# A change to a kernel

A Trainium2 kernel in raw Bass. Each change is traced through the code before it is run; then its result is given, and at the end why.

## The inputs

From the reference program:

~~~python
D_MODEL = 1024
BATCH = 1
SEQ = 512
DEPTH = 1
N_HEADS = 8
HEAD_DIM = 64
ATT_WIDTH = N_HEADS * HEAD_DIM
PATTERNS = ((128, 1), (512, 4), (2048, 16))
SSM_GROUPS = 16
SSM_GROUP_CH = 16
SSM_WIDTH = SSM_GROUPS * SSM_GROUP_CH
SSM_STATE = 64
D_FF = 2048
CONV_W = 3
IN_WIDTH = 3 * ATT_WIDTH + SSM_WIDTH + 2 * D_MODEL
EPS = 1e-6
NEG_INF = -1e30
DEPTH_2 = 2
MIX_WIDTH = D_MODEL
ATTN_HEADS = 8
ATTN_HEAD_DIM = 64
ATTN_DIM = ATTN_HEADS * ATTN_HEAD_DIM
CONV_DIM = D_MODEL // 4
CONV_WIDTH = 3
POOL_WINDOWS = (2, 4, 8, 16)
N_POOL_GROUPS = len(POOL_WINDOWS)
POOL_DIM = D_MODEL // 4
POOL_GD = POOL_DIM // N_POOL_GROUPS
D_FF_2 = 2816
Q_BLOCK = 128
RMS_EPS = 1e-6
SPLIT_SIZES = (ATTN_DIM, ATTN_DIM, ATTN_DIM, CONV_DIM, CONV_DIM, CONV_DIM, POOL_DIM)
IN_PROJ_WIDTH = sum(SPLIT_SIZES)
SPLIT_POINTS = tuple(int(v) for v in np.cumsum(SPLIT_SIZES)[:-1])
_drawn_inputs = setup_inputs
def setup_inputs(seed=0):
    out = dict(first_inputs(seed))
    for name, value in second_inputs(seed + 1).items():
        if name != "x":
            out[name + "_2"] = value
    return out
def setup_inputs(seed=0):
    import zlib
    import numpy as np
    out = dict(_drawn_inputs(seed))
    spreads = {}
    factors = {'g_mix': 8.0,
     'b_gate': 8.0,
     'a_re': 64.0,
     'a_im': 60.408,
     'log_dt': 64.0,
     'b_re': 64.0,
     'b_im': 64.0,
     'c_re': 64.0,
     'c_im': 64.0,
     'b_glu': 8.0,
     'g_ffn': 6.137,
     'b_conv': 8.0}
    for name, (base, spread) in spreads.items():
        noise = np.random.default_rng([zlib.crc32(name.encode()), seed]).standard_normal(out[name].shape)
        drawn = base * np.exp(spread * noise) if base else spread * noise
        out[name] = __import__('jax').numpy.asarray(drawn.astype(out[name].dtype))
    for name, factor in factors.items():
        out[name] = (out[name] * factor).astype(out[name].dtype)
    return out
~~~

## The kernel

This version passes the check below. Parts that the changes do not touch are left out, as marked.

~~~python
from collections import namedtuple
from contextlib import ExitStack
import concourse.bass as bass
from concourse import mybir
F32 = mybir.dt.float32
F32R = mybir.dt.float32r
ALU = mybir.AluOpType
ACT = mybir.ActivationFunctionType
P = 128
T = 512
D = 1024
DC = D // P
# ... lines 13 to 15 left out
TB = T // P
# ... lines 17 to 23 left out
HALF2 = 11
# ... lines 25 to 31 left out
MIX2_IN = 10
# ... lines 33 to 57 left out
NORMS = 3 * LAYERS + 1
# ... lines 59 to 64 left out
        self.eng, self.sem, self.at, self.calls = eng, sem, 0, 0
# ... lines 66 to 74 left out
def program(nc, d):
    ctx = ExitStack()
    with ctx:
        def sb(name, shape, dt=F32):
            return ctx.enter_context(nc.sbuf_tensor(name, shape, dt))
        def sem(name):
            return ctx.enter_context(nc.semaphore(name))
# ... lines 82 to 88 left out
        h_hi = sb("h_hi", [P, HALF2, T], F32R)
        h_lo = sb("h_lo", [P, HALF2 + 1, T], F32R)
# ... lines 91 to 118 left out
        f_sq, gf_sq, f_acc, cross, cross_acc, gf_acc = (slot(n) for n in range(6))
        root_f, inv_f, inv_u, scaled, gf_total, cross_total, grown = (
            slot(11)[:, 128 + 4 * n:132 + 4 * n] for n in range(7))
        totals = slot(11)[:, 144:144 + 2 * TB]
        x_sum = stat[:, 0:TB]
        root_x, inv_x = stat[:, 0:TB], stat[:, TB:2 * TB]
# ... lines 125 to 168 left out
        ada_row = [slot(20)[:, 0:2 * P], slot(20)[:, 2 * P:4 * P], slot(22)]
        gate_sum, shift_sum, gate2_sum = slot(20, 2), slot(18, 4), slot(24, 2)
        x_sq = slots(0, 8)
# ... lines 172 to 179 stand in the diff
        halves = (slice(0, T // 2), slice(T // 2, T))
        half_bank, half_rows = (unit_bank[1], unit_bank[0]), (stat_bank, mix[0])
        sum_bank = (mix[1], *score, unit_bank[0])
        root_last = out_bank[:, TB:2 * TB]
        carry = stat_bank
        x_ux = mix
        group_bank = (*unit_bank, score[1])
# ... lines 187 to 193 stand in the diff
        ada_loaded = [sem(f"ada_loaded{i}") for i in range(DC)]
        second_loaded = [sem(f"second_loaded{i}") for i in range(DC)]
        third_loaded = sem("third_loaded")
# ... lines 197 to 207 left out
        u_full, u_last, totals_ready = sem("u_full"), sem("u_last"), sem("totals_ready")
        x1_sums, x1_root, x1_inverse, x1_spread = (
            sem(n) for n in ("x1_sums", "x1_root", "x1_inverse", "x1_spread"))
        sums_ready, cross_ready, cross_sums, grown_ready, root_ready, inverse_ready, spread_ready, rstd_ready = (
            sem(n) for n in ("sums_ready", "cross_ready", "cross_sums", "grown_ready", "root_ready",
# ... lines 213 to 216 left out
        taken = [sem(f"taken{i}") for i in range(2)]
# ... lines 218 to 226 left out
        fsq_ready = sem("fsq_ready")
# ... lines 228 to 231 left out
        x_ready = sem("x_ready")
# ... lines 233 to 261 left out
            sem(n) for n in ("pool_in", "pool_done", "phi_ready", "conv2_ready", "chi_ready", "cat_ready"))
        vec_step, act_step = sem("vec_step"), sem("act_step")
        pool_step, turn_ready = sem("pool_step"), sem("turn_ready")
        vec_passed = sem("vec_passed")
# ... lines 266 to 271 stand in the diff
            at, n = TABS[name]
            return tabs[:, at + a:at + (n if b is None else b)]
        def as32(ap):
            return ap.bitcast(F32)
# ... lines 276 to 292 left out
        def _(sp_eng):
# ... lines 294 to 423 left out
            for c in (*POOL_SUMS, DC - 1):
                if c in POOL_SUMS:
                    e.wait_ge(x_summed, DC + POOL_SUMS.index(c) + 1)
                else:
                    e.wait_ge(x_ready, DC * (NORMS - 1) + 1)
# ... lines 429 to 431 left out
        def _(e):
# ... lines 433 to 483 left out
            e.sem_inc(turn_ready, 1)
# ... lines 485 to 492 left out
            def grow_x(r):
                e.wait_ge(totals_ready, r + 1)
# ... lines 495 to 497 left out
                if r == 0:
                    e.tensor_tensor(x_sum, scaled, inv_f, ALU.mult).then_inc(grown_ready, 1)
# ... lines 500 to 504 left out
                e.tensor_tensor(x_sum, x_sum, grown, ALU.add).then_inc(grown_ready, 1)
# ... lines 506 to 541 left out
        def _(e):
# ... lines 543 to 586 left out
            def keep_warm(n, bank=score[0]):
                for _ in range(n):
                    e.matmul(bank[:, 0:P], tab("ident"), tab("ident"), start=True, stop=True)
            def token_sums(sums, src, first=True, last=True, blocks=range(TB)):
                for b in blocks:
                    mm = e.matmul(sums[:, b:b + 1], src[:, b * P:(b + 1) * P], tab("ones", 0, 1),
                                  start=first and b == 0, stop=last and b == TB - 1)
                return mm
# ... lines 595 to 605 left out
            def third_high(p, c):
# ... lines 607 to 609 left out
                for w in (w_hi, w_lo):
                    e.matmul(unit_bank[0][:], w[:, 0, c * P:(c + 1) * P], u_hi[:, c, :],
                             start=c == 0 and w is w_hi, stop=False)
            def third_rest(p, early):
                for c in range(early):
                    e.matmul(unit_bank[0][:], w_hi[:, 0, c * P:(c + 1) * P], u_lo[:, c, :], start=False, stop=False)
# ... lines 616 to 639 left out
            def last_unit(r, p, n_k):
# ... lines 641 to 655 left out
                def sums(hf, src, first):
                    for b in (2 * hf, 2 * hf + 1):
                        mm = e.matmul(square_sum[:, b:b + 1], src[:, b * P:(b + 1) * P], tab("ones", 0, 1),
# ... lines 659 to 663 left out
                def sums_of_last(hf):
                    e.wait_ge(half_squared, hf + 1)
                    sums(hf, gf_sq, False).then_inc(half_summed, 1)
# ... lines 667 to 687 left out
                    e.matmul(sum_bank[n][:, halves[1]], tab("ident"), f[:, c, halves[1]], start=False,
                             stop=True).then_inc(x_joined, 1)
            def first_norm():
# ... lines 691 to 713 stand in the diff
            def h_chunk(h0):
                return lambda c: e.wait_ge(h_ready, h0 + c + 1)
            def down(p0, h0, n_k, pairs=DC // 2, joined=None):
# ... lines 717 to 720 left out
                if joined is not None:
                    p = p0 + looped
                    unit(p, 0, from_h, from_h_lo, range(n_k))
                    unit(p, 1, from_h, from_h_lo, range(n_k), bank=joined_bank, begin=joined == 0, end=joined == 1)
            def turn_v(free, free_at, src_sem, src_at, done):
                e.wait_ge(free, free_at)
                e.wait_ge(src_sem, src_at)
                for i in range(TB):
                    mm = e.transpose(out_bank[:, i * P:(i + 1) * P], vT_st[:, i * P:(i + 1) * P], tab("ident"))
                mm.then_inc(done, 1)
            def mixer2(l):
                pm = mix2(l)
                def values(j):
                    J = HEAD_PAIRS * l + j
                    e.wait_ge(v2_ready, J + 1)
                    e.wait_ge(a_ready, 8 * J + 2 * TB)
                    for i in range(TB):
                        for h in range(2):
                            rows = slice(HD * h, HD * h + HD)
                            mm = e.matmul(out_bank[rows, i * P:T], v_nat[:, i, rows],
                                          a_turned[h][:, i * T:(i + 1) * T - i * P], start=i == 0, stop=i == TB - 1)
                    mm.then_inc(pv2_done, 1)
                def head_pair(j):
                    J = HEAD_PAIRS * l + j
                    def z(h):
                        if h == 0:
                            for s in range(2):
                                e.wait_ge(taken[s], pm + 2 * j + 2)
                            e.wait_ge(qk_turned, 64 * (J + 1))
                        for n, b in enumerate(WIDEST_FIRST):
# ... lines 751 to 754 left out
                            if 2 * J + h:
                                e.wait_ge(a_ready, TB * (2 * J + h - 1) + n + 1)
                            e.matmul(z_bank[b][:, 0:(b + 1) * P], q[rows, b * P:(b + 1) * P], k[rows, 0:(b + 1) * P],
                                     start=True, stop=True).then_inc(z_done, 1)
                    def turn_logs(h):
                        for n, b in enumerate(WIDEST_FIRST):
                            e.wait_ge(log_a_ready, 8 * J + TB * h + n + 1)
# ... lines 762 to 765 left out
                    unit(pm + 2 * j + 1, 1, from_u, from_u_lo, range(DC // 2), signal="first", end=False)
# ... lines 767 to 769 left out
                    unit(pm + 2 * j + 1, 1, from_u, from_u_lo, range(DC // 2, DC), first=DC // 2, signal="last", begin=False)
                    in_unit(pm + 2 * j + 2, 0)
                    turn_logs(0)
                    turn_v(o2_taken, J + 1, taken[0], pm + 2 * j + 3, v2_turned)
                    z(1)
                    in_unit(pm + 2 * j + 2, 1)
                    in_unit(pm + 2 * j + 3, 0)
# ... lines 777 to 780 left out
                in_unit(pm + 2 * HEAD_PAIRS + 1, 1)
# ... lines 782 to 790 left out
                with e.Fori(0, DC // 2) as i:
                    unit(pm + MIX2_IN + i, 0, from_h, from_h_lo, EIGHT,
                         before=cat_chunk)
                    unit(pm + MIX2_IN + i, 1, from_h, from_h_lo, EIGHT)
                norm(3 * l + 2, ffn2(l, 1) + 1)
            def ada_part(half, k):
                e.wait_ge((second_loaded if half else ada_loaded)[k], 16)
                for q in range(4):
                    mm = e.matmul(out_bank[32 * q:32 * q + 32, 0:2 * P], c_act[:, k:k + 1].broadcast_to([P, 32]),
# ... lines 800 to 823 left out
            for k in EIGHT:
                ada_part(0, k)
                if k == 3:
                    e.wait_ge(x_added, 1)
                    token_sums(score[1][:, 0:TB], x_sq[:, 0, :]).then_inc(x0_sums, 1)
# ... lines 829 to 1021 left out
            for l in range(LAYERS):
                for s_ffn in range(2):
                    k_norm = 2 * s_ffn
                    for half in range(2):
# ... lines 1026 to 1030 left out
                        with e.Fori(2 - 2 * half, HALF2) as i:
# ... lines 1032 to 1035 left out
                        down(p0 + HALF2, 16 + 44 * l + 22 * s_ffn + HALF2 * half, HALF2, DC // 2 - last,
                             half if r < NORMS - 1 else None)
                    if last:
                        p = p0 + HALF2 + DC // 2 - 1
                        unit(p, 0, from_h, from_h_lo, range(HALF2))
                        last_unit(r, p, HALF2)
                    else:
                        norm(r, (ffn2(l + 1, 0) if s_ffn else mix2(l)) + 1)
# ... lines 1044 to 1046 left out
        def _(e):
# ... lines 1048 to 1050 left out
            def refill(p, s, n=D):
# ... lines 1052 to 1055 left out
                e.activation(w_hi[:, s, 0:n], raw[:, s, 0:n], ACT.Copy).then_inc(hi_ready, 1)
            def square(q, c):
                if c >= 2:
                    e.wait_ge(sq_used, DC * q + c - 1)
                e.activation(sq[:, c % 2, :], x[:, c, :], ACT.Square).then_inc(sq_ready, 1)
            def token_root(out, src):
                e.activation(out, src, ACT.Sqrt, bias=eps[:], scale=1.0 / D).then_inc(root_ready, 1)
            def f_squares(p, s, part, c, g):
                e.wait_ge(taken[s], p + 2)
                settled()
                fc = part[:, bass.ds(c, 1), :].rearrange("p a t -> p (a t)")
                e.activation(f_sq, fc, ACT.Square).then_inc(fsq_ready, 1)
                if g is not None:
                    e.activation(gf_sq, fc, ACT.Square, scale=g(c)).then_inc(fsq_ready, 1)
            def first_high(q, s):
                e.wait_ge(first_loaded[s], 16 * (q + 1))
                e.activation(first_hi[:, s, :], first_raw[:, s, :], ACT.Copy).then_inc(first_hi_ready, 1)
            def norm(r, p, part, g):
                ahead = r < NORMS - 1
                g = g if ahead else None
                def pair(i):
                    for s in range(2):
                        refill(p + i + 1, s, D if r in (2, 5) or r == 0 else RING)
                        f_squares(p + i, s, part, 2 * i + s, g)
# ... lines 1080 to 1088 left out
                f_squares(p, 0, part, DC - 2, g)
                if not ahead:
                    for hf, cs in enumerate(halves):
                        e.wait_ge(half_taken, hf + 1)
                        e.activation(gf_sq[:, cs], part[:, DC - 1, cs], ACT.Square).then_inc(half_squared, 1)
                        at = slice(2 * hf, 2 * hf + 2)
                        e.wait_ge(half_summed, hf + 1)
                        e.activation(root_last[:, at], square_sum[:, at], ACT.Sqrt, bias=eps[:],
                                     scale=1.0 / D).then_inc(half_root, 1)
# ... lines 1098 to 1101 left out
                    for n, c in enumerate(PE_SUMS):
                        e.wait_ge(x_joined, n + 1)
                        e.activation(x[:, c, halves[1]], sum_bank[n][:, halves[1]], ACT.Copy).then_inc(x_copied, 1)
                        if n:
                            store(n - 1)
                    store(len(PE_SUMS) - 1)
                    return
# ... lines 1109 to 1118 stand in the diff
                    e.activation(u_hi[:, c, :], x[:, c, :], ACT.Identity, scale=gain).then_inc(uhi_ready, 1)
# ... lines 1120 to 1126 stand in the diff
                        e.wait_ge(grown_ready, r + 1)
                        token_root(root_u, x_sum)
                refill(p + 1, 1)
                e.wait_ge(spread_ready, 2 * r + 2)
                e.activation(rstd[:], out_bank[:], ACT.Copy).then_inc(rstd_ready, 1)
            def first_norm(p):
                def high(p, s, c):
# ... lines 1134 to 1137 left out
                    e.activation(uc, xc, ACT.Identity, scale=final_gain[:, bass.ds(c, 1)]).then_inc(uhi_ready, 1)
                def squares(p, s, c):
                    high(p, s, c)
                    xc = x[:, bass.ds(c, 1), :].rearrange("p a t -> p (a t)")
                    e.activation(f_sq, xc, ACT.Square).then_inc(fsq_ready, 1)
                    e.activation(gf_sq, xc, ACT.Square, scale=col("g_final", c)).then_inc(fsq_ready, 1)
# ... lines 1144 to 1153 left out
                refill(p + 1, 0)
                squares(p, 0, DC - 2)
                squares(p, 1, DC - 1)
# ... lines 1157 to 1165 stand in the diff
            def post_gain(r):
                table, at = (cols, COLS["norm_g"][0]) if r % 3 == 2 else (half_g, 0)
                return lambda c: table[:, bass.ds(at + (2 * r - 1) * DC + c, 1)]
# ... lines 1169 to 1181 left out
            for c in range(DC):
                e.activation(x_sq[:, c, :], x[:, c, :], ACT.Square).then_inc(x_squared, 1)
            def take_row(used, m, row):
                e.wait_ge(ada_used, used)
                e.activation(ada_row[m], row, ACT.Copy).then_inc(row_ready, 1)
            e.wait_ge(x0_sums, 1)
            e.activation(root_x, score[1][:, 0:TB], ACT.Sqrt, bias=eps[:], scale=1.0 / D).then_inc(x0_root, 1)
            take_row(DC, 0, out_bank[:, 0:2 * P])
# ... lines 1190 to 1194 left out
            e.activation(third_hi[:], third_raw[:], ACT.Copy).then_inc(hi_ready, 1)
            for c in range(2, 4):
                shifted(0, c)
            take_row(2 * DC, 1, out_bank[:, 0:2 * P])
# ... lines 1199 to 1201 left out
            for s in range(2):
                e.wait_ge(unit_done, s + 1)
                e.activation(us[:, s, :].rearrange("p (s k) -> p s k", s=STRIDE),
                             unit_bank[s].rearrange("p (k s) -> p s k", s=STRIDE), ACT.Copy).then_inc(taken[s], 1)
            def stage_q(bank):
                e.activation(q_st, bank[:], ACT.Copy, scale=-ATT_SCALE).then_inc(taken[0], 1)
            refill(in_pair(0, 1), 0)
            stage_q(group_bank[2])
            for n, bank in enumerate((score[0], *mix, out_bank)):
                e.wait_ge(B_turned, n + 1)
                e.activation(slot(12 + n), bank[:], ACT.Copy).then_inc(B_ready, 1)
            def gate(s, g):
                settled()
                e.activation(gates[:, bass.ds(g, 1), :].rearrange("p a t -> p (a t)"), unit_bank[s][:],
                             ACT.Identity, bias=col("b_gate", g)).then_inc(taken[s], 1)
            def take_out(j):
                e.wait_ge(pv_done, j + 1)
                e.activation(h_hi[:, 7 + j, :], out_bank[:], ACT.Copy).then_inc(ohi_ready, 1)
            def heads(j):
                def exps(n):
# ... lines 1222 to 1224 left out
                    e.activation(nsc[:, h, 0:W], nsc[:, h, 0:W], ACT.Exp, bias=stat[:, n:n + 1],
                                 scale=-1.0).then_inc(p_ready, 1)
                def divide(n):
# ... lines 1228 to 1230 left out
                    e.activation(nsc[:, h, 0:W], nsc[:, h, 0:W], ACT.Identity,
                                 scale=stat[:, 16 + n:17 + n]).then_inc(p_scaled, 1)
                last = j == HEAD_PAIRS - 1
                refill(in_pair(j, 1), 1)
                e.activation(k_st, unit_bank[1][:], ACT.Copy).then_inc(taken[1], 1)
                refill(in_pair(j, 2), 0)
                e.activation(vT_st, unit_bank[0][:], ACT.Copy).then_inc(taken[0], 1)
                if j:
                    take_out(j - 1)
                else:
                    for n, bank in enumerate((*score, *mix)):
                        e.wait_ge(bu_done, n + 1)
                        e.activation(f[:, n, :], bank[:], ACT.Copy).then_inc(bu_ready, 1)
                for n, (p, s) in enumerate(((2, 1), (3, 0), (3, 1), (4, 0))):
# ... lines 1245 to 1247 left out
                    else:
                        e.wait_ge(s_done, 8 * j + 8)
                        stage_q(unit_bank[0])
                    if j == 1 and n in (1, 2):
                        e.wait_ge(k_done, n)
                        e.activation(K_small[0:32, 4 * n - 4:4 * n, :].rearrange("p i n -> p (i n)"),
                                     stat_bank[0:32, :], ACT.Copy).then_inc(k_taken, 1)
                    if last and n in (1, 2):
                        e.wait_ge(y_done, n)
                        e.activation(y_chunk[:, 4 * n - 4:4 * n, :].rearrange("p i k -> p (i k)"), stat_bank[:],
                                     ACT.Copy).then_inc(y_taken, 1)
# ... lines 1259 to 1275 left out
            for m in range(2):
                e.wait_ge(yy_ready, m + 1)
                e.activation(h_hi[:, 5 + m, :].rearrange("p (k s) -> p k s", s=STRIDE),
                             ssm_y[:, m, :].rearrange("p (s k) -> p k s", s=STRIDE), ACT.Copy).then_inc(yhi_ready, 1)
# ... lines 1280 to 1282 left out
            def merge(i, n):
# ... lines 1284 to 1287 left out
                for s in range(2):
# ... lines 1289 to 1291 left out
                    e.activation(u_hi[:, bass.ds(2 * i + s, 1), :].rearrange("p a t -> p (a t)"),
                                 out_bank[:], ACT.Copy).then_inc(mhi_ready, 1)
# ... lines 1294 to 1296 left out
            def squares_along(q, p0, refills):
# ... lines 1298 to 1307 left out
                for hf, cs in enumerate(halves):
# ... lines 1309 to 1312 left out
                    e.activation(sq[:, (DC - 1) % 2, cs], x[:, DC - 1, cs], ACT.Square).then_inc(x_half_squared, 1)
# ... lines 1314 to 1317 left out
            e.activation(root_f, square_sum, ACT.Sqrt, bias=eps[:], scale=1.0 / D).then_inc(x1_root, 1)
# ... lines 1319 to 1327 left out
            for half in range(2):
                p0 = FFN1 + half * FFN1_HALF
                def hidden1(i, first=False):
# ... lines 1331 to 1338 left out
                    e.activation(a_pad[:, 2:T + 2], banks[0][:], ACT.Copy).then_inc(first_taken if first else taken[0], 1)
# ... lines 1340 to 1347 left out
                    e.activation(h_hi[:, bass.ds(i, 1), :].rearrange("p a t -> p (a t)"), ffn_h,
                                 ACT.Copy).then_inc(hhi_ready, 1)
# ... lines 1350 to 1359 left out
            for l in range(LAYERS):
                for s_ffn in range(2):
                    e.preload_act_table_set("silu_and_others")
                    r = 3 * l + 2 * s_ffn + 1
                    for half in range(2):
                        p0 = ffn2(l, s_ffn, half)
                        h0 = 16 + 44 * l + 22 * s_ffn + HALF2 * half
                        def hidden(i, n, ahead=True):
# ... lines 1368 to 1377 left out
                            e.activation(h_hi[:, bass.ds(i, 1), :].rearrange("p a t -> p (a t)"), ffn_h,
                                         ACT.Copy).then_inc(hhi_ready, 1)
# ... lines 1380 to 1395 left out
                    pm = mix2(l)
                    e.preload_act_table_set("natural_log_exp_and_others")
                    refill(pm + 2, 0)
                    def take_out(j):
                        e.wait_ge(pv2_done, HEAD_PAIRS * l + j + 1)
                        settled()
                        e.activation(h_hi[:, j, :], out_bank[:], ACT.Copy).then_inc(ohi2_ready, 1)
                    for j in range(HEAD_PAIRS):
                        J = HEAD_PAIRS * l + j
                        def size(h, n):
                            b = WIDEST_FIRST[n]
                            W = (b + 1) * P
                            e.wait_ge(z_done, 8 * J + TB * h + n + 1)
                            e.activation(softp[:, b, 0:W], z_bank[b][:, 0:W], ACT.Abs).then_inc(act_step, 1)
                        def shrunk(h, n, step):
# ... lines 1411 to 1413 left out
                            e.activation(az, az, ACT.Exp, scale=-1.0).then_inc(act_step, 1)
# ... lines 1415 to 1432 left out
                        def weights(h):
                            if h == 0 and J:
                                e.wait_ge(pv2_done, J)
                            for n, b in enumerate(WIDEST_FIRST):
                                e.wait_ge(log_a_turned, 8 * J + TB * h + n + 1)
# ... lines 1438 to 1450 left out
                    for m in range(2):
                        e.wait_ge(conv2_ready, 2 * l + m + 1)
                        e.activation(h_hi[:, 4 + m, :], cx[:, 2 + m, :], ACT.Copy).then_inc(chi_ready, 1)
                    take_out(HEAD_PAIRS - 1)
                    for m in range(2):
                        e.wait_ge(pool_done, 2 * l + m + 1)
                        settled()
                        e.activation(h_hi[:, 6 + m, :], score[m][:], ACT.Identity,
                                     scale=col("pool_scale", 2 * l + m)).then_inc(phi_ready, 1)
# ... lines 1460 to 1463 left out
        def _(e):
# ... lines 1465 to 1468 left out
            def passed():
                e.sem_inc(vec_passed, 1)
            def flat(ap):
                return ap.rearrange("p a t -> p (a t)")
            for free in (*taken, o_taken, o2_taken):
                e.sem_inc(free, 1)
# ... lines 1475 to 1481 left out
            e.sem_inc(prep_ready, 1)
# ... lines 1483 to 1534 left out
            e.reciprocal(inv_x, root_x).then_inc(x0_inverse, 1)
# ... lines 1536 to 1591 left out
            def take_half(half):
# ... lines 1593 to 1600 left out
                e.sem_inc(mod_ready, 1)
# ... lines 1602 to 1620 left out
            e.sem_inc(B_padded, 1)
# ... lines 1622 to 1678 left out
            def split_out(j):
                e.wait_ge(ohi_ready, j + 1)
                e.tensor_tensor(h_lo[:, j, :], out_bank[:], as32(h_hi[:, 7 + j, :]), ALU.subtract).then_inc(o_taken, 1)
# ... lines 1682 to 1684 left out
            def heads(j):
# ... lines 1686 to 1692 left out
                def weigh(n):
# ... lines 1694 to 1698 left out
                    e.reciprocal(stat[:, 16 + n:17 + n], stat[:, 8 + n:9 + n]).then_inc(p_weighted, 1)
                def take_probs(n):
# ... lines 1701 to 1704 left out
                    e.tensor_copy(pT(h, b).rearrange("p i t -> p (i t)"), mix[h][:, 0:(b + 1) * P]).then_inc(
# ... lines 1706 to 1712 left out
                e.tensor_copy(v_nat.rearrange("p i d -> p (i d)"), out_bank[:]).then_inc(v_ready, 1)
                weigh(0)
                weigh(1)
                for n in range(0, 2 * TB, 2):
# ... lines 1717 to 1728 left out
                    if n >= 4 and j == 0:
                        grow(C_grown, STRIDE + 1, per_state("c_re"), per_state("c_im"), True, (n // 2 - 2,), (4, 6))
                        if n == 6:
                            e.sem_inc(C_ready, 1)
# ... lines 1733 to 1764 left out
            for i in range(DC // 2):
                for s in range(2):
# ... lines 1767 to 1772 left out
                    e.tensor_tensor(slot(25), unit_bank[s][:], g_att, ALU.mult).then_inc(taken[s], 1)
                    e.wait_ge(taken[s], p + 2)
                    e.tensor_tensor(out_bank[:], stat_bank[:], slot(25), ALU.add).then_inc(merged_ready, 1)
# ... lines 1776 to 1792 left out
            for k in range(DC):
                add_ada(k, 64, 2 * DC, ada_shift[k % 3], (*score, *mix), shift_sum)
                if k:
# ... lines 1796 to 1798 left out
                    e.sem_inc(sq_used, 1)
# ... lines 1800 to 1807 left out
            e.reciprocal(inv_f, root_f).then_inc(x1_inverse, 1)
            take_turned(4, 24, score[1])
            amplify(1, "g_ffn", 32)
            e.sem_inc(mod_ready, 1)
# ... lines 1812 to 1822 left out
            e.sem_inc(prep_ready, 1)
            for half in range(2):
                p0 = FFN1 + half * FFN1_HALF
                def hidden1(i, first=False):
# ... lines 1827 to 1842 left out
                    else:
                        e.wait_ge(unit_done, 2 * (p0 + i) + 2)
                        e.tensor_tensor(ffn_h, unit_bank[1][:], ffn_s, ALU.mult).then_inc(taken[1], 1)
# ... lines 1846 to 1850 left out
                if half == 0:
                    for i in range(1, HALF1):
                        for k in range(2 * i - 2, 2 * i if i <= DC // 2 else 2 * i - 2):
                            add_ada(k, 80, 6 * DC, ada_gate[:, k % 4, :], mix, gate2_sum)
                        hidden1(i)
                    take_reduced(4, out_bank, 40, DC)
# ... lines 1857 to 1862 left out
            def last_halves(g):
# ... lines 1864 to 1868 left out
                def inverse(hf):
                    at = slice(2 * hf, 2 * hf + 2)
                    e.wait_ge(half_root, hf + 1)
                    e.reciprocal(inv_f[:, at], root_last[:, at]).then_inc(half_inverse, 1)
                def scale(hf, c, out, done):
# ... lines 1874 to 1879 left out
                for c in range(DC):
# ... lines 1881 to 1884 left out
                    scale(0, c, f[:, c, halves[0]], f_scaled)
                e.wait_ge(half_spread, 2)
                for c in range(DC - 1):
                    scale(1, c, f[:, c, halves[1]], f_scaled if c in POOL_SUMS else t_ready)
                c, cs = DC - 1, halves[1]
                step(e.scalar_tensor_tensor(unit_bank[1][:, cs], f[:, c, cs], g(c), half_rows[1][:, cs], ALU.mult,
                                            ALU.mult))
                e.tensor_tensor(x[:, c, cs], unit_bank[1][:, cs], x[:, c, cs], ALU.add).then_inc(x_ready, 1)
            def norm(r, p, take, part, g, update):
                ahead, crossed = r < NORMS - 1, 0 < r < NORMS - 1
# ... lines 1895 to 1898 left out
                if crossed:
# ... lines 1900 to 1903 left out
                def add_gf(c, out):
                    e.wait_ge(fsq_ready, 2 * (DC * r + c) + 2)
                    step(e.tensor_tensor(out, gf_run, gf_sq, ALU.add))
                def cross_of(c, fc):
                    settled()
                    step(e.scalar_tensor_tensor(cross, row(x, c), g(c), fc, ALU.mult, ALU.mult))
                def add_cross(out):
                    step(e.tensor_tensor(out, cross_run, cross, ALU.add))
# ... lines 1912 to 1921 stand in the diff
                    if direct:
                        cross_of(c, unit_bank[s][:])
                    take(p, s, c)
                    if crossed and not direct:
                        e.wait_ge(taken[s], p + 2)
                        cross_of(c, row(f, c))
                    if crossed:
                        add_cross(cross_run)
                    e.wait_ge(fsq_ready, 2 * DC * r + (2 if ahead else 1) * c + 1)
# ... lines 1931 to 1933 left out
                    e.sem_inc(fsq_added, 1)
                with e.Fori(0, DC // 2 - 1) as i:
                    turn = step.enter(i, 2 * ((2 if crossed else 0) + 1 + ahead))
                    for s in range(2):
                        chunk(p + i, s, 2 * i + s)
                step.at = turn + (DC // 2 - 1) * 2 * ((2 if crossed else 0) + 1 + ahead)
                p = p + DC // 2 - 1
                chunk(p, 0, DC - 2, 2)
                if not ahead:
                    last_halves(g)
                    return
# ... lines 1945 to 1952 stand in the diff
                for c in range(DC):
                    update(c)
                    if c == 5:
                        e.wait_ge(root_ready, 2 * r + 2)
                        e.reciprocal(inv_u, root_u).then_inc(inverse_ready, 1)
# ... lines 1958 to 1962 left out
            def take_x(p, s, c):
                xc = flat(x[:, bass.ds(c, 1), :])
                e.scalar_tensor_tensor(xc, unit_bank[s][:], mod[:, bass.ds(40 + c, 1)], xc, ALU.mult,
                                       ALU.add).then_inc(taken[s], 1)
            def take_f(p, s, c):
                fc = flat(f[:, bass.ds(c, 1), :])
                e.tensor_tensor(fc, unit_bank[s][:], fc, ALU.add).then_inc(taken[s], 1)
            def take_new(p, s, c):
                settled()
                e.tensor_copy(flat(f[:, bass.ds(c, 1), :]), unit_bank[s][:]).then_inc(taken[s], 1)
            def first_norm(p):
# ... lines 1974 to 1977 left out
                def chunk(p, s, c, own=True, final=False):
# ... lines 1979 to 1985 left out
                    e.wait_ge(fsq_ready, 2 * c + 1)
                    step(e.tensor_tensor(f_acc if final else first_f_run, first_f_run, f_sq, ALU.add))
                    e.wait_ge(fsq_ready, 2 * c + 2)
                    step(e.tensor_tensor(gf_acc if final else first_gf_run, first_gf_run, gf_sq, ALU.add))
                    e.sem_inc(cross_ready if final else fsq_added, 1)
# ... lines 1991 to 1999 left out
                e.reciprocal(inv_f, root_f).then_inc(inverse_ready, 1)
                e.wait_ge(spread_ready, 1)
                for c in range(DC):
                    e.scalar_tensor_tensor(x[:, c, :], x[:, c, :], col("g_final", c), stat_bank[:], ALU.mult,
# ... lines 2004 to 2020 stand in the diff
                def f_out(p0, joined):
                    with e.Fori(0, DC // 2 - joined) as i:
                        for s in range(2):
                            e.wait_ge(unit_done, 2 * (p0 + i) + s + 1)
                            take_new(p0 + i, s, 2 * i + s)
                    if joined:
                        p = p0 + DC // 2 - 1
                        e.wait_ge(unit_done, 2 * p + 1)
                        take_new(p, 0, DC - 2)
                        e.wait_ge(unit_done, 2 * p + 2)
                        e.sem_inc(taken[1], 1)
                for s_ffn in range(2):
                    r = 3 * l + 2 * s_ffn + 1
                    for half in range(2):
                        p0 = ffn2(l, s_ffn, half)
                        h0 = 16 + 44 * l + 22 * s_ffn + HALF2 * half
                        def hidden(i, first=False):
                            p, banks = p0 + i, score if first else unit_bank
# ... lines 2039 to 2053 left out
                                            as32(flat(h_hi[:, bass.ds(i, 1), :])), ALU.subtract).then_inc(h_ready, 1)
                        if half == 0:
                            hidden(0, True)
                        with e.Fori(1 - half, HALF2) as i:
# ... lines 2058 to 2064 stand in the diff
                    A, B = padded[:, 0, :], padded[:, 1, :]
                    Z = 16
                    lower, upper = slice(0, 64), slice(64, P)
                    def trailing(dst, src, lag, rows=slice(0, P)):
# ... lines 2069 to 2089 left out
                    def take(p, s, out):
                        e.wait_ge(unit_done, 2 * p + s + 1)
                        e.tensor_tensor(out, unit_bank[s][:], rstd[:], ALU.mult).then_inc(taken[s], 1)
                    def take_q(j):
                        p = pm + 2 * j
                        e.wait_ge(unit_done, 2 * p + 1)
                        e.scalar_tensor_tensor(q_st, unit_bank[0][:], ATT_SCALE, rstd[:], ALU.mult,
                                               ALU.mult).then_inc(taken[0], 1)
                    def split_out(j):
                        e.wait_ge(ohi2_ready, HEAD_PAIRS * l + j + 1)
                        e.tensor_tensor(h_lo[:, j, :], out_bank[:], as32(h_hi[:, j, :]), ALU.subtract).then_inc(o2_taken, 1)
                    def head_pair(j):
                        J = HEAD_PAIRS * l + j
                        last = j == HEAD_PAIRS - 1
                        def keep(h, n):
                            b = WIDEST_FIRST[n]
                            at, W = 8 * J + TB * h + n + 1, (b + 1) * P
# ... lines 2107 to 2109 left out
                        def sum_kept(h, n):
                            b = WIDEST_FIRST[n]
                            at, W = 8 * J + TB * h + n + 1, (b + 1) * P
# ... lines 2113 to 2116 left out
                        def log_weight(h, n):
                            b = WIDEST_FIRST[n]
                            at, W = 8 * J + TB * h + n + 1, (b + 1) * P
# ... lines 2120 to 2137 left out
                        def take_k():
                            take(pm + 2 * j + 2, 1, f[:, HEAD_PAIRS + 1, :] if last else k_st)
# ... lines 2140 to 2142 left out
                        take(pm + 2 * j + 1, 1, f[:, j, :])
# ... lines 2144 to 2146 left out
                        e.tensor_copy(v_nat.rearrange("p i d -> p (i d)"), out_bank[:]).then_inc(v2_ready, 1)
                        if last:
                            take(pm + 2 * j + 2, 0, f[:, HEAD_PAIRS, :])
                        else:
                            e.wait_ge(z_done, 8 * J + 2 * TB)
# ... lines 2152 to 2155 left out
                        take(pm + 2 * j + 3, 0, f[:, HEAD_PAIRS + 2, :] if last else vT_st)
# ... lines 2157 to 2165 left out
                    take(pm + 1, 0, vT_st)
# ... lines 2167 to 2172 left out
                    take(pm + 2 * HEAD_PAIRS + 1, 1, f[:, HEAD_PAIRS + 3, :])
                    e.wait_ge(taken[1], pm + 2 * HEAD_PAIRS + 3)
# ... lines 2175 to 2179 left out
                                        ALU.subtract).then_inc(cat_ready, 1)
                    split_out(HEAD_PAIRS - 1)
                    for m in range(2):
# ... lines 2183 to 2189 stand in the diff
def _cols(v):
    return v.reshape(-1, P).T
def _layout(a):
# ... lines 2193 to 2244 left out
    for l in range(LAYERS):
        for s in range(2):
            pair = np.stack([_tiles(a["ffn_w_gate_2"][l, s]), _tiles(a["ffn_w_up_2"][l, s])], axis=1)
            gu.append(pair.reshape(4 * HALF2, P, D))
# ... lines 2249 to 2271 left out
~~~

## The check

Each version is built for the chip and then run in the instruction-level simulator with its race detector on. The run must end, and the outputs must be finite and agree with the reference within bounds. A version can fail by a data race, a semaphore race, a deadlock, NaN or inf, wrong values, a read of memory that it has not written, or a refusal by the build. The simulator fills memory that was never written with NaN and refuses most reads of bytes that still belong to an earlier tile.

## Change 1, to the kernel above

~~~diff
--- before.py
+++ after.py
@@ -172,8 +172,9 @@
         banks = [ctx.enter_context(nc.psum_tensor(n, [P, T], F32)) for n in
                  ("unit_bank0", "unit_bank1", "stat_bank", "score0", "score1", "mix0", "mix1", "out_bank")]
         unit_bank, stat_bank, score, mix, out_bank = banks[0:2], banks[2], banks[3:5], banks[5:7], banks[7]
-        square_sum, gf_sum, cross_sum = out_bank[:, 0:TB], mix[0][:, 0:TB], mix[0][:, TB:2 * TB]
-        root_u = mix[0][:, 3 * TB:4 * TB]
+        square_sum, gf_sum, cross_sum = (out_bank[:, n * TB:(n + 1) * TB] for n in (0, 1, 2))
+        root_u = out_bank[:, 3 * TB:4 * TB]
+        first_gf_sum, first_root_u = mix[0][:, 0:TB], mix[0][:, 3 * TB:4 * TB]
         f_run, gf_run, cross_run = score[0][:], score[1][:], mix[0][:]
         first_f_run, first_gf_run = mix[0][:], mix[1][:]
         z_bank = banks[3:7]
@@ -187,7 +188,8 @@
         joined_bank = mix[1]
         def last_bank(r):
             return unit_bank[1] if r % 3 == 2 else joined_bank
-        scaled_bank = (mix[1], unit_bank[1])
+        def scaled_bank(r):
+            return mix[0], (joined_bank if r % 3 == 2 else unit_bank[1])
         consts_loaded = sem("consts_loaded")
         x_loaded = sem("x_loaded")
         cols_loaded, masks_loaded = sem("cols_loaded"), sem("masks_loaded")
@@ -266,6 +268,7 @@
         out_stored = sem("out_stored")
         x_half_taken, x_half_squared = sem("x_half_taken"), sem("x_half_squared")
         f_scaled, x_summed = sem("f_scaled"), sem("x_summed")
+        last_kept = sem("last_kept")
         def col(name, i=0, n=1):
             return cols[:, bass.ds(COLS[name][0] + i, n)]
         def tab(name, a=0, b=None):
@@ -691,23 +694,21 @@
                 def sums():
                     e.wait_ge(cross_ready, 1)
                     token_sums(square_sum, f_acc).then_inc(sums_ready, 1)
-                    token_sums(gf_sum, gf_acc).then_inc(cross_sums, 1)
+                    token_sums(first_gf_sum, gf_acc).then_inc(cross_sums, 1)
                 first_units(FIRST_OF_NORM, {3: sums, 4: lambda: spread(1, inv_f, stat_bank),
                                             6: lambda: spread(2, inv_u, mix[1])})
             def norm(r, p):
                 e.wait_ge(fsq_added, (DC - 1) * (r + 1))
                 token_sums(square_sum, f_acc, last=False)
-                keep_warm(3)
                 e.wait_ge(fsq_ready, 2 * DC * r + 2 * (DC - 1) + 1)
                 token_sums(square_sum, f_sq, first=False).then_inc(sums_ready, 1)
-                keep_warm(3)
+                keep_warm(2)
                 spread(2 * r + 1, inv_f, stat_bank)
                 e.wait_ge(cross_ready, r + 1)
                 mm = token_sums(gf_sum, gf_acc)
                 if r:
                     mm = token_sums(cross_sum, cross_acc)
                 mm.then_inc(cross_sums, 1)
-                keep_warm(4)
                 first_units(FIRST_OF_NORM + r, {0: lambda: third_high(p, 0), 1: lambda: third_high(p, 1),
                                                 6: lambda: spread(2 * r + 2, inv_u, out_bank)})
                 third_rest(p, THIRD_EARLY)
@@ -1109,10 +1110,11 @@
                 e.wait_ge(unit_done, 2 * p + 2)
                 e.wait_ge(fsq_added, (DC - 1) * (r + 1))
                 e.activation(f_sq, last_bank(r)[:], ACT.Square).then_inc(fsq_ready, 1)
-                e.wait_ge(taken[1], p + 2)
-                e.activation(gf_sq, part[:, DC - 1, :], ACT.Square, scale=g(DC - 1)).then_inc(fsq_ready, 1)
                 e.wait_ge(sums_ready, r + 1)
                 token_root(root_f, square_sum)
+                e.wait_ge(taken[1], p + 2)
+                e.activation(gf_sq, last_bank(r)[:], ACT.Square, scale=g(DC - 1)).then_inc(fsq_ready, 1)
+                e.activation(f[:, DC - 1, :], last_bank(r)[:], ACT.Copy).then_inc(last_kept, 1)
                 for c in range(DC):
                     e.wait_ge(x_ready, DC * r + c + 1)
                     gain = col("norm_g", 2 * r * DC + c)
@@ -1120,7 +1122,7 @@
                     if c == 0:
                         e.wait_ge(cross_sums, r + 1)
                         n = 2 * TB if r else TB
-                        e.activation(totals[:, 0:n], mix[0][:, 0:n], ACT.Copy).then_inc(totals_ready, 1)
+                        e.activation(totals[:, 0:n], out_bank[:, TB:TB + n], ACT.Copy).then_inc(totals_ready, 1)
                     if c < DC - 2:
                         e.activation(u_all[:, c, :], x[:, c, :], ACT.Identity, scale=gain).then_inc(u_full, 1)
                     if c == 3:
@@ -1157,9 +1159,9 @@
                 e.wait_ge(sums_ready, 1)
                 token_root(root_f, square_sum)
                 e.wait_ge(cross_sums, 1)
-                e.activation(totals[:, 0:TB], gf_sum, ACT.Copy).then_inc(totals_ready, 1)
+                e.activation(totals[:, 0:TB], first_gf_sum, ACT.Copy).then_inc(totals_ready, 1)
                 e.wait_ge(grown_ready, 1)
-                token_root(root_u, x_sum)
+                token_root(first_root_u, x_sum)
                 refill(p + 1, 1)
                 e.wait_ge(spread_ready, 2)
                 e.activation(rstd[:], mix[1][:], ACT.Copy).then_inc(rstd_ready, 1)
@@ -1912,10 +1914,9 @@
                 def chunk(p, s, c, ahead_of_last=0):
                     if ahead_of_last == 1:
                         e.wait_ge(fsq_ready, 2 * (DC * r + c) + 1)
-                        e.tensor_copy(f[:, c, :], last_bank(r)[:]).then_inc(taken[s], 1)
-                        if crossed:
-                            e.wait_ge(taken[s], p + 2)
-                            cross_of(c, f[:, c, :])
+                        cross_of(c, last_bank(r)[:])
+                        e.sem_inc(taken[s], 1)
+                        add_cross(cross_acc)
                         return
                     e.wait_ge(unit_done, 2 * p + s + 1)
                     direct = crossed and take is take_new
@@ -1945,8 +1946,6 @@
                 chunk(p, 1, DC - 1, 1)
                 e.wait_ge(root_ready, 2 * r + 1)
                 e.reciprocal(inv_f, root_f).then_inc(inverse_ready, 1)
-                if crossed:
-                    add_cross(cross_acc)
                 add_gf(DC - 1, gf_acc)
                 e.sem_inc(cross_ready, 1)
                 e.wait_ge(spread_ready, 2 * r + 1)
@@ -2004,17 +2003,19 @@
                                            ALU.mult).then_inc(x_ready, 1)
                     if c == 1:
                         e.wait_ge(root_ready, 2)
-                        step(e.reciprocal(inv_u, root_u))
+                        step(e.reciprocal(inv_u, first_root_u))
                         e.tensor_tensor(inv_u, inv_u, inv_f, ALU.mult).then_inc(inverse_ready, 1)
                 e.wait_ge(rstd_ready, 1)
             def post_gain(r):
                 table, at = (cols, COLS["norm_g"][0]) if r % 3 == 2 else (half_g, 0)
                 return lambda c: table[:, bass.ds(at + (2 * r - 1) * DC + c, 1)]
-            def post_norm(g):
+            def post_norm(r, g):
                 def update(c):
-                    step(e.scalar_tensor_tensor(scaled_bank[c % 2][:], f[:, c, :], g(c), stat_bank[:], ALU.mult,
-                                                ALU.mult))
-                    e.tensor_tensor(x[:, c, :], scaled_bank[c % 2][:], x[:, c, :], ALU.add).then_inc(x_ready, 1)
+                    out = scaled_bank(r)[c % 2][:]
+                    if c == DC - 1:
+                        e.wait_ge(last_kept, r)
+                    step(e.scalar_tensor_tensor(out, f[:, c, :], g(c), stat_bank[:], ALU.mult, ALU.mult))
+                    e.tensor_tensor(x[:, c, :], out, x[:, c, :], ALU.add).then_inc(x_ready, 1)
                 return update
             first_norm(p0 + HALF1)
             for l in range(LAYERS):
@@ -2058,7 +2059,7 @@
                             hidden(i)
                         if half == 0:
                             f_out(p0 + HALF2, r < NORMS - 1)
-                    norm(r, p0 + HALF2, take_f, f, post_gain(r), post_norm(post_gain(r)))
+                    norm(r, p0 + HALF2, take_f, f, post_gain(r), post_norm(r, post_gain(r)))
                     if s_ffn:
                         continue
                     pm, r = mix2(l), 3 * l + 2
@@ -2183,7 +2184,7 @@
                         e.wait_ge(phi_ready, 2 * l + m + 1)
                         e.scalar_tensor_tensor(h_lo[:, 6 + m, :], score[m][:], col("pool_scale", 2 * l + m),
                                                as32(h_hi[:, 6 + m, :]), ALU.mult, ALU.subtract).then_inc(cat_ready, 1)
-                    norm(r, pm + MIX2_IN, take_new, f, post_gain(r), post_norm(post_gain(r)))
+                    norm(r, pm + MIX2_IN, take_new, f, post_gain(r), post_norm(r, post_gain(r)))
 def _tiles(w):
     K, F = w.shape
     return w.reshape(K // P, P, F // P, P).transpose(2, 1, 0, 3).reshape(F // P, P, K)
~~~

### Trace

1. The hunks, in order.
- H1: `gf_sum`, `cross_sum` and `root_u` move from `mix[0]` to `out_bank` columns 4:8, 8:12 and 12:16 (TB = 4). `square_sum` stays at 0:4. `first_gf_sum` and `first_root_u` keep the old `mix[0]` places.
- H2: `scaled_bank(r)` is `mix[0]` for even chunks. For odd chunks it is `mix[1]` when r%3==2, else `unit_bank[1]`.
- H3: new semaphore `last_kept`.
- H4: PE `first_norm` sums into `first_gf_sum`. PE `norm` loses three `keep_warm` calls and gains `keep_warm(2)`, all on `score[0]`.
- H5: ScalarE takes `token_root(root_f, ...)` first, reads `last_bank(r)` for `gf_sq`, and copies it to `f[:, 7, :]`, incrementing `last_kept`.
- H6: the `totals` copy reads `out_bank[:, TB:TB + n]`.
- H7: ScalarE `first_norm` uses the `first_` names.
- H8: VectorE last chunk: `cross_of(c, last_bank(r)[:])`, a standalone `e.sem_inc(taken[s], 1)`, then `add_cross(cross_acc)`.
- H9: the later `add_cross(cross_acc)` is removed.
- H10: the first reciprocal reads `first_root_u`. `update` uses `scaled_bank(r)` and waits on `last_kept` at c = 7.
- H11, H12: `post_norm(r, ...)` call sites.

2. Range of r. The callers give r = 3l+1, 3l+2, 3l+3. The indices `44 * l` and DEPTH_2 = 2 suggest LAYERS = 2, so NORMS = 7 and r runs 1 to 6. The definition of LAYERS is left out. r = 6 returns early through `last_halves`, so the changed code runs for r = 1 to 5, where `crossed` is true. Dropping `if crossed` changes nothing there.

3. First norm (H4, H7, H10). Writers and readers were renamed together and the bytes are unchanged.

4. `last_kept` counts. ScalarE increments once per norm 1 to 5, on the Copy's completion. VectorE waits for r: 1 at r = 1, 3 at r = 3, 5 at r = 5. The counts match, so `update(7)` reads a written `f[:, 7, :]`.

5. Deadlock? At r = 1:
- ScalarE's Square brings `fsq_ready` to 31.
- PE sums and `sums_ready` reaches 2.
- ScalarE roots, then waits for `taken[1]` ≥ p+2.
- VectorE increments that after `fsq_ready` 31, needing nothing later.
- `add_gf(7)` waits for `fsq_ready` 32, which follows.

No cycle forms.

6. Written bits in `out_bank`. `token_sums(gf_sum)` starts with `start=True`. The Trainium skill, PSUM — Partial Sum Buffer, states that this clears the bits of the whole bank and not the data, and that later matmuls overwrite where the bit is clear. The `square_sum` group has already ended in PE order. `cross_sum` starts again and leaves the data in 4:8 intact. `totals[:, 0:8]` receives gf then cross, the same layout as before. The values are right.

7. Bank sharing on `out_bank`.
- ScalarE's root read of 0:4 completes before `root_ready`, which leads to `inverse_ready`. The body of `spread` is left out, but it consumes `inv_f`, so it must follow that inverse. The gf and cross matmuls come after it in PE order.
- The `totals` read waits on `cross_sums`.
- `root_u` is written after `grown_ready`, which follows `totals_ready`.
- VectorE reads `root_u` after `root_ready` 2r+2.
- `spread(2r+2, inv_u, out_bank)` consumes that reciprocal's result.

The chain orders every pair.

8. `last_bank(r)` between VectorE and ScalarE (H8, H5). Does `taken[1]` signal that VectorE has finished reading the bank?
- Before the change, the increment was attached: `e.tensor_copy(...).then_inc(taken[s], 1)`.
- Now `cross_of` issues `step(e.scalar_tensor_tensor(cross, ..., fc, ...))` and `e.sem_inc(taken[s], 1)` follows as its own instruction.
- The `settled()` in `cross_of` comes before the instruction, not after it.
- The same PSUM page says an increment done by the sequencer can fire once the earlier instruction is dispatched, not completed. It also says two engines on one bank and quadrant collide, reads against reads included.
- What decides the case is whether `step` emits a wait on its instruction's completion right after it. That body (lines 66 to 74, 1465 to 1468) is left out.
- The printed uses give evidence. `step(e.reciprocal(inv_u, root_u))` is followed at once by a dependent `tensor_tensor` reading `inv_u`. `update` has `step(stt)` followed by an add reading its output. `step(add ...)` is followed by `e.sem_inc(cross_ready ...)` as the release of `gf_acc` to PE.
- Those read-after-write pairs have no other printed wait. The Trainium skill, VectorE: DVE Perf Modes, says such pairs read stale data without a semaphore.
- The class fields `eng, sem, at` and the counting in `step.enter` fit an increment followed by a wait.

On that reading, the `sem_inc` sits behind a completion wait, and ScalarE's two reads of the bank start after VectorE's read ends. The suspicion closes on inferred behaviour of `step`.

9. Release of the bank to PE. `taken[1]` also frees `unit_bank[1]`, and ScalarE now reads `last_bank(r)` after that increment.
- At r = 2 and 5 the bank is `unit_bank[1]`. At r = 1, 3 and 4 it is `mix[1]`.
- The Square completes before `fsq_ready` 2·8r+16, which leads to `add_gf`, `cross_ready` and PE's `first_units`.
- The Copy comes after the Square, and that chain does not cover it.
- PE's next printed writes are `third_high` into `unit_bank[0]`. The banks of `first_units` are left out.
- Those units read `u_hi`, produced by ScalarE activations issued after the Copy and signalled by `uhi_ready`. VectorE's odd updates wrote `unit_bank[1]` up to c = 7 in the old code, so PE's reuse of it comes after `x_ready` for chunk 7. That now follows `last_kept`.
- At r = 2 and 5, `unit_bank[1]` is therefore covered through `update(7)`.
- At r = 1, 3 and 4, `mix[1]` is next used well after the norm.

10. `scaled_bank(r)` against the Copy. At r = 1 the last bank is `mix[1]` and the updates write `mix[0]` and `unit_bank[1]`. At r = 2 the last bank is `unit_bank[1]` and the updates write `mix[0]` and `mix[1]`. The two are disjoint in both cases.
- `mix[0]` holds `cross_run`, last read by `add_cross(cross_acc)`, a stepped VectorE instruction ahead of `update(0)`.
- No ScalarE or PE access to `mix[0]` remains in this norm after H1 and H6.

11. Other moved accesses.
- ScalarE overwrites `gf_sq` after `taken[1]`, which follows `add_gf` of chunk 6 in VectorE's stepped order.
- ScalarE writes `f[:, 7, :]` with no VectorE reader until `last_kept`.
- `cross_acc` is written before `cross_ready`.

12. `keep_warm(2)` writes `score[0]`, which is `f_run`. It runs after `fsq_added` 7(r+1), as the removed calls did. That increment follows the sum into `f_acc`. The removed calls carried no waits.

13. Legality. `cross_of` has one PSUM tensor input, `x` in SBUF and a pointer scalar. `update` has one PSUM input per instruction, and its PSUM writes are fp32. One more semaphore is added, and the total cannot be formed.

14. Weighing. No certain fault appears: counts, bits and values hold. The riskiest new access is ScalarE's read of `last_bank(r)` behind the standalone `e.sem_inc(taken[s], 1)`, closed by `step(...)` in `cross_of` if it waits for completion. Next is the late Copy, closed by `e.wait_ge(last_kept, r)`. A data race is the likeliest failure, but the forecast is a pass.

Verdict before the run: it passes the check (chance of passing: 66 in 100).

### Result

The version passed the check. It also gave the right result on a Trainium2 chip.

## Why change 1 passed

A near version failed with a data race:

~~~text
PsumBankConflict: PSUM bank conflict (core 0): Activation READ(out_bank) and the earlier PE WRITE(out_bank) both use PSUM bank 7, partitions 0-31, and nothing orders them: the earlier instruction is PE instruction #2672 and engine Activation is only synchronized with PE instructions through #2668.
Prior Instruction I-4273 :  PE Matmult out=[dt.float32@out_bank_set+7:[[512, 128], [1, 1]]] in=[dt.float32@tabs_set+128:[[2048, 128], [1, 1]], dt.float32@arena_set+2944:[[13312, 128], [1, 128]]] start_tensor_calc=False stop_tensor_calc=True tile_size=(128, 128) tile_position=(0, 0)  update:S[cross_sums]++1
[cut]
~~~

From that version to this one:

~~~diff
--- before.py
+++ after.py
@@ -175,4 +175,5 @@
         square_sum, gf_sum, cross_sum = (out_bank[:, n * TB:(n + 1) * TB] for n in (0, 1, 2))
         root_u = out_bank[:, 3 * TB:4 * TB]
+        first_gf_sum, first_root_u = mix[0][:, 0:TB], mix[0][:, 3 * TB:4 * TB]
         f_run, gf_run, cross_run = score[0][:], score[1][:], mix[0][:]
         first_f_run, first_gf_run = mix[0][:], mix[1][:]
@@ -694,5 +695,5 @@
                     e.wait_ge(cross_ready, 1)
                     token_sums(square_sum, f_acc).then_inc(sums_ready, 1)
-                    token_sums(gf_sum, gf_acc).then_inc(cross_sums, 1)
+                    token_sums(first_gf_sum, gf_acc).then_inc(cross_sums, 1)
                 first_units(FIRST_OF_NORM, {3: sums, 4: lambda: spread(1, inv_f, stat_bank),
                                             6: lambda: spread(2, inv_u, mix[1])})
@@ -1159,7 +1160,7 @@
                 token_root(root_f, square_sum)
                 e.wait_ge(cross_sums, 1)
-                e.activation(totals[:, 0:TB], gf_sum, ACT.Copy).then_inc(totals_ready, 1)
+                e.activation(totals[:, 0:TB], first_gf_sum, ACT.Copy).then_inc(totals_ready, 1)
                 e.wait_ge(grown_ready, 1)
-                token_root(root_u, x_sum)
+                token_root(first_root_u, x_sum)
                 refill(p + 1, 1)
                 e.wait_ge(spread_ready, 2)
@@ -2003,5 +2004,5 @@
                     if c == 1:
                         e.wait_ge(root_ready, 2)
-                        step(e.reciprocal(inv_u, root_u))
+                        step(e.reciprocal(inv_u, first_root_u))
                         e.tensor_tensor(inv_u, inv_u, inv_f, ALU.mult).then_inc(inverse_ready, 1)
                 e.wait_ge(rstd_ready, 1)
~~~

The exposed place was `out_bank`, which the change makes hold `square_sum`, `gf_sum`, `cross_sum` and `root_u` together. The rule comes from the Trainium skill, PSUM — Partial Sum Buffer: two engines on one bank and quadrant collide even at disjoint columns. The message agrees.

In PE's `first_norm`, `token_sums(square_sum, f_acc).then_inc(sums_ready, 1)` is followed at once by four more matmuls. ScalarE's `token_root(root_f, square_sum)` waits only for `e.wait_ge(sums_ready, 1)`. In the near version those matmuls were `token_sums(gf_sum, gf_acc)`, into `out_bank`. The message names PE #2672 writing `out_bank_set+7`, the last of columns 4 to 7, with `cross_sums`++. ScalarE was synchronized only through #2668, four instructions earlier. The reader's instruction is cut, but ScalarE's next read of `out_bank` there, the `totals` copy, waits for `cross_sums`, which #2672 itself raises, so the reader is that root.

This version sends the four matmuls to `first_gf_sum` in `mix[0]`, where `gf_sum` lay before the change, so they share no bank with the root's read. `first_root_u` also stays in `mix[0]`; no run shows whether it alone was needed (not run).

In `norm(r, p)` the shared bank holds because `spread(2 * r + 1, inv_f, stat_bank)` stands before `token_sums(gf_sum, gf_acc)`. It takes `inv_f`, which follows `e.wait_ge(root_ready, 2 * r + 1)`; its body is left out.

The trace in hindsight. Step 7 carried the forecast for `norm`: `spread` takes `inv_f`, so the gf and cross matmuls follow the root's read. Step 3 closed the first norm on "the bytes are unchanged". That is true, but it missed why the `first_` names matter: `first_norm` has no `spread` between its two `token_sums`.

Step 2 rested on the left-out LAYERS, step 7 on the body of `spread`, step 8 on a guess that `step` waits for completion, and step 9 on the banks of `first_units`. The race detector's pass settles steps 8 and 9 for the simulator: ScalarE's reads of `last_bank(r)` were ordered. It does not show which left-out line orders them.

To carry over. When small sums are moved into a PSUM bank that another engine reads, check every caller of the moved names: each PE write to that bank must be covered by the reader's wait, or must itself follow the read. Disjoint columns do not separate the two accesses.
